# Near-attention software pipeline: one more stage between the sigmoid products and the transposes, with later loading of V

A Trainium2 kernel in Tile, reviewed for correctness before it was run.

## The reference

~~~python
import math
import jax, jax.numpy as jnp
from jax import lax
import numpy as np
D_MODEL = 1024
BATCH = 1
SEQ = 2048
DEPTH = 1
D_MIX = D_MODEL
D_POOL = D_MIX // 2
D_ATTN = D_MIX - D_POOL
POOL_WINDOWS = (2, 4, 8, 16)
N_POOL_GROUPS = len(POOL_WINDOWS)
POOL_GROUP_DIM = D_POOL // N_POOL_GROUPS
HEAD_DIM = 64
N_HEADS = D_ATTN // HEAD_DIM
Q_BLOCK = 128
D_FF = 4 * D_MODEL
D_IN_PROJ = D_POOL + 3 * D_ATTN
EPS = 1e-6
kernel_name = "hymba_pool_stickbreak_block"
def rmsnorm(x, g):
    xf = x.astype(jnp.float32)
    r = lax.rsqrt(jnp.mean(xf * xf, axis=-1, keepdims=True) + EPS)
    return (xf * r * g.astype(jnp.float32)).astype(x.dtype)
def pool_mixer(u, pool_w, pool_scale):
    B, S, _ = u.shape
    ug = u.reshape(B, S, N_POOL_GROUPS, POOL_GROUP_DIM)
    pos = jnp.arange(S, dtype=jnp.int32)
    outs = []
    for g, w in enumerate(POOL_WINDOWS):
        xg = ug[:, :, g, :].astype(jnp.float32)
        cs = jnp.cumsum(xg, axis=1)
        cs_lag = jnp.pad(cs, ((0, 0), (w, 0), (0, 0)))[:, :S]
        count = jnp.minimum(pos + 1, w).astype(jnp.float32)[None, :, None]
        mean = (cs - cs_lag) / count
        outs.append(mean - xg)
    pooled = jnp.stack(outs, axis=2)
    mapped = jnp.einsum('bsgc,gcd->bsgd', pooled, pool_w.astype(jnp.float32))
    y = mapped.reshape(B, S, D_POOL) * pool_scale.astype(jnp.float32)
    return y.astype(u.dtype)
def stick_breaking_attention(q, k, v):
    B, H, S, Dh = q.shape
    scale = 1.0 / math.sqrt(Dh)
    n_blocks = S // Q_BLOCK
    outs = []
    for i in range(n_blocks):
        q0, end = i * Q_BLOCK, (i + 1) * Q_BLOCK
        qb = q[:, :, q0:end]
        kb = k[:, :, :end]
        vb = v[:, :, :end]
        z = jnp.einsum('bhqd,bhkd->bhqk', qb, kb).astype(jnp.float32) * scale
        t_idx = q0 + jnp.arange(Q_BLOCK, dtype=jnp.int32)
        s_idx = jnp.arange(end, dtype=jnp.int32)
        mask = s_idx[None, :] < t_idx[:, None]
        log1m = jnp.where(mask, jax.nn.log_sigmoid(-z), 0.0)
        tail = lax.cumsum(log1m, axis=3, reverse=True) - log1m
        log_a = jax.nn.log_sigmoid(z) + tail
        a = jnp.where(mask, jnp.exp(log_a), 0.0)
        ob = jnp.einsum('bhqk,bhkd->bhqd', a, vb.astype(jnp.float32))
        outs.append(ob)
    o = jnp.concatenate(outs, axis=2)
    return o.astype(q.dtype)
def setup_inputs(seed: int = 0) -> dict:
    key = jax.random.key(seed)
    ks = jax.random.split(key, 12)
    f32 = jnp.float32
    x = jax.random.normal(ks[0], (BATCH, SEQ, D_MODEL), f32)
    norm1_g = 1.0 + 0.02 * jax.random.normal(ks[1], (D_MODEL,), f32)
    w_in = jax.random.normal(ks[2], (D_MODEL, D_IN_PROJ), f32) * D_MODEL ** -0.5
    pool_w = jax.random.normal(ks[3], (N_POOL_GROUPS, POOL_GROUP_DIM, POOL_GROUP_DIM), f32) * POOL_GROUP_DIM ** -0.5
    pool_scale = 0.5 + 0.02 * jax.random.normal(ks[4], (D_POOL,), f32)
    pool_out_g = 1.0 + 0.02 * jax.random.normal(ks[5], (D_POOL,), f32)
    attn_out_g = 1.0 + 0.02 * jax.random.normal(ks[6], (D_ATTN,), f32)
    w_out = jax.random.normal(ks[7], (D_MIX, D_MODEL), f32) * D_MIX ** -0.5
    norm2_g = 1.0 + 0.02 * jax.random.normal(ks[8], (D_MODEL,), f32)
    w_up = jax.random.normal(ks[9], (D_MODEL, D_FF), f32) * D_MODEL ** -0.5
    w_down = jax.random.normal(ks[10], (D_FF, D_MODEL), f32) * D_FF ** -0.5
    final_g = 1.0 + 0.02 * jax.random.normal(ks[11], (D_MODEL,), f32)
    return {"x": x, "norm1_g": norm1_g, "w_in": w_in, "pool_w": pool_w,
            "pool_scale": pool_scale, "pool_out_g": pool_out_g, "attn_out_g": attn_out_g,
            "w_out": w_out, "norm2_g": norm2_g, "w_up": w_up, "w_down": w_down,
            "final_g": final_g}
def reference(x, norm1_g, w_in, pool_w, pool_scale, pool_out_g, attn_out_g,
              w_out, norm2_g, w_up, w_down, final_g):
    B, S, _ = x.shape
    h = x
    for _ in range(DEPTH):
        hn = rmsnorm(h, norm1_g)
        proj = jnp.einsum('bsd,de->bse', hn, w_in)
        u_pool = proj[..., :D_POOL]
        q = proj[..., D_POOL:D_POOL + D_ATTN]
        k = proj[..., D_POOL + D_ATTN:D_POOL + 2 * D_ATTN]
        v = proj[..., D_POOL + 2 * D_ATTN:]
        to_heads = lambda t: t.reshape(B, S, N_HEADS, HEAD_DIM).transpose(0, 2, 1, 3)
        y_pool = pool_mixer(u_pool, pool_w, pool_scale)
        o = stick_breaking_attention(to_heads(q), to_heads(k), to_heads(v))
        y_attn = o.transpose(0, 2, 1, 3).reshape(B, S, D_ATTN)
        mixed = jnp.concatenate([rmsnorm(y_pool, pool_out_g),
                                 rmsnorm(y_attn, attn_out_g)], axis=-1)
        h = h + jnp.einsum('bse,ed->bsd', mixed, w_out)
        hn2 = rmsnorm(h, norm2_g)
        up = jnp.einsum('bsd,df->bsf', hn2, w_up)
        act = jnp.square(jax.nn.relu(up))
        h = h + jnp.einsum('bsf,fd->bsd', act, w_down)
    return rmsnorm(h, final_g)
_drawn_inputs = setup_inputs
def setup_inputs(seed=0):
    import zlib
    import numpy as np
    out = dict(_drawn_inputs(seed))
    spreads = {}
    factors = {'norm1_g': 3.139,
     'pool_scale': 2.688,
     'pool_out_g': 17.772,
     'attn_out_g': 17.814,
     'norm2_g': 10.589,
     'final_g': 7.978}
    for name, (base, spread) in spreads.items():
        noise = np.random.default_rng([zlib.crc32(name.encode()), seed]).standard_normal(out[name].shape)
        drawn = base * np.exp(spread * noise) if base else spread * noise
        out[name] = __import__('jax').numpy.asarray(drawn.astype(out[name].dtype))
    for name, factor in factors.items():
        out[name] = (out[name] * factor).astype(out[name].dtype)
    return out
~~~

## The kernel before

This version passed the check below.

Parts that the change does not touch are left out, as marked.

~~~python
from contextlib import ExitStack, nullcontext
import concourse.bass as bass
import concourse.tile as tile
from concourse import mybir
from concourse._compat import with_exitstack
from concourse.masks import make_identity
F32 = mybir.dt.float32
F32R = mybir.dt.float32r
BF16 = mybir.dt.bfloat16
I32 = mybir.dt.int32
AF = mybir.ActivationFunctionType
ALU = mybir.AluOpType
P = 128
S = 2048
D = 1024
T = 512
NT = S // T
KD = D // P
H = 8
DH = 64
NF = 4 * D // P
FB = 4
G = 4
WAHEAD = 5
TB = T // P
WARM = 9
SCRATCH = 2048
WINDOWS = (2, 4, 8, 16)
PAD = 15
EPS = 1e-6
RATIO_FRONT = (0.3, 0.4, 0.15, 0.4, 0.4, 0.3)
RATIO_TAIL = 0.6
SR = 3
LB = 4
UA = 4
LA = 5
DA = 2
POOL, EARLY, FIRST = (0, 1, 2, 3), (4, 8, 12, 5, 9, 13), (4, 8, 5, 9, 12, 13)
@with_exitstack
def hymba_block(ctx: ExitStack, tc: tile.TileContext, xT, gains, w_in, pool_w, w_out, w_up, w_down, out):
    nc = tc.nc
    PS = bass.MemoryType.PSUM
    pool = lambda name, bufs, **kw: ctx.enter_context(tc.tile_pool(name=name, bufs=bufs, **kw))
    const = pool("const", 1)
    vp = pool("vp", 2)
    dram = pool("dram", 1, space=bass.MemoryType.DRAM)
    wp = hpb = hpa = pa = bigp = x0p = ntp = tmp = att = psd = psx = psz = pst = pso = olp = accp = acc2p = acc3p = None
    def open_pools(scope):
        nonlocal hpb, wp, tmp, ntp, psd, psx, psz, pst, pso
        fpool = lambda name, bufs, **kw: scope.enter_context(tc.tile_pool(name=name, bufs=bufs, **kw))
# ... lines 51 to 59 left out
    def open_big(scope):
        nonlocal hpa, bigp
        hpa = scope.enter_context(tc.tile_pool(name="hpa", bufs=KD))
        bigp = scope.enter_context(tc.tile_pool(name="bigp", bufs=1))
    def open_att(scope):
        nonlocal att
        att = scope.enter_context(tc.tile_pool(name="att", bufs=2, side="right"))
    def open_out(scope):
        nonlocal accp, olp
        fpool = lambda name, bufs, **kw: scope.enter_context(tc.tile_pool(name=name, bufs=bufs, reuse_waits="tile", **kw))
        accp, olp = fpool("accp", 1), fpool("olp", 2)
    def open_last(scope, last_scope):
        nonlocal acc2p, acc3p
        fpool = lambda name, bufs, to: to.enter_context(tc.tile_pool(name=name, bufs=bufs, side="right", reuse_waits="tile"))
# ... lines 74 to 77 left out
    zero = ntp.tile([P, T], F32, tag="nt", name="zero")
    nc.vector.memset(zero, 0.0)
    ident = const.tile([P, P], F32, name="ident")
    make_identity(nc, ident)
    identr = const.tile([P, P], F32R, name="identr")
    nc.vector.tensor_copy(identr, ident)
    const.tile([P, P // 2], F32, name="gap")
    later_keys = const.tile([P, 2, 2, P], mybir.dt.int8, name="later_keys")
# ... lines 86 to 91 left out
    for n in (D, D // 2):
        inv[n] = const.tile([P, 1], F32, name=f"inv{n}")
        nc.vector.memset(inv[n], 1.0 / n)
    recip = const.tile([P, PAD], F32, name="recip")
    for i in range(PAD):
        nc.vector.memset(recip[:, i:i + 1], 1.0 / (i + 1))
    gt = const.tile([P, 36], F32, name="gains")
    g1, g2, gf, gp, ga, gs = (gt[:, a:b] for a, b in ((0, 8), (8, 16), (16, 24), (24, 28), (28, 32), (32, 36)))
    ones = const.tile([P, 1], F32, name="ones")
    nc.vector.memset(ones, 1.0)
    left = [const.tile([P, TB, H], F32, name=f"left{j}") for j in range(NT)]
    zall = const.tile([P, NT], F32, name="zall")
    zeros = const.tile([1, 1], I32, name="zeros")
    rlast = const.tile([P, 2, T], F32, name="rlast")
    sslast = const.tile([P, T], F32, name="sslast")
    yrlast = const.tile([P, 2, 2, TB], F32R, name="yrlast")
    carry = const.tile([P, len(WINDOWS), PAD], F32, name="carry")
    nc.vector.memset(carry, 0.0)
    qs = [[dram.tile([P, T], F32R, name=f"qs{h}_{j}") for j in range(NT)] for h in range(H)]
    ks = [[dram.tile([P, T], F32R, name=f"ks{h}_{j}") for j in range(NT)] for h in range(H)]
    vs = [[dram.tile([P, T], F32R, name=f"vs{h}_{j}") for j in range(NT)] for h in range(H)]
    os_ = [dram.tile([H // 2, P, T], F32, name=f"os{j}") for j in range(NT)]
    mx = [[dram.tile([P, 2, T], F32R, name=f"mx{j}_{k}") for k in range(KD)] for j in range(NT)]
    hs = [dram.tile([KD, P, T], F32, name=f"hs{j}") for j in range(NT)]
    su = [[[dram.tile([P, 2, T], F32, name=f"su{q}_{i}_{c}") for c in range(2)] for i in range(7)] for q in range(2)]
    sd = [[[dram.tile([P, 2, T], F32, name=f"sd{q}_{i}_{c}") for c in range(8)] for i in range(7)] for q in range(2)]
    sdi = {i: [[dram.tile([P, 2, T], F32, name=f"sdi{i}_{n}_{c}") for c in range(4)] for n in range(4)] for i in (1, 2, 3, 5)}
    wi = {i: {n: [dram.tile([P, 4, 256], F32, name=f"wi{i}_{n}_{c}") for c in range(2)]
              for n in ("P5", "P6", "P7", "P4")} for i in (1, 2, 3, 5)}
    td = [[dram.tile([P, 4, 256], F32, name=f"td{i}_{c}") for c in range(8)] for i in range(3)]
# ... lines 122 to 131 left out
    def load_raw(i):
        while len(raws) <= min(i, len(wlist) - 1):
            raw = wp.tile([P, 2, G, P], F32, tag="raw", name="raw")
            last_load[0] = nc.sync.dma_start(raw, wlist[len(raws)].rearrange("p (x k) c -> p x k c", x=2))
            raws.append(raw)
    def weights(first, n):
        for i in range(len(grans), min(first + WAHEAD, 2 * len(wlist))):
            load_raw(i // 2)
            hl = wp.tile([P, 2, G, P], F32R, tag="hl", name="hl", align_bytes=256, bufs=WAHEAD)
# ... lines 141 to 144 left out
    def products(ps, hls, acts, half_behind=None):
        n = len(acts)
        for k, (hi, lo) in enumerate(acts):
            hl, c = hls[k // G], k % G
# ... lines 149 to 154 left out
    def add_square(ss, c, first):
        if first:
            nc.scalar.activation(ss, c, AF.Square)
        else:
            sq = ntp.tile([P, T], F32, tag="nt", name="sq")
            nc.scalar.activation(sq, c, AF.Square)
            nc.vector.tensor_tensor(ss, ss, sq, ALU.add)
    def sum_tile():
        return tmp.tile([P, T], F32, tag="ss", name="ss", bufs=2)
# ... lines 164 to 168 left out
    def mean_squares(parts, n, where=None, tag="px"):
        pm = (where or psx).tile([P, T], F32, tag=tag, name="pm")
        for c in range(TB):
            for i, ss in enumerate(parts):
                marks["pm"] = nc.tensor.matmul(pm[:, c:c + 1], ss[:, c * P:(c + 1) * P], inv[n],
                                               start=(i == 0), stop=(i == len(parts) - 1))
        return pm[:, 0:TB]
    def inv_root(pm, eng):
        v, w = vp.tile([P, 3 * TB], F32, tag="v", name="v"), pm.shape[-1]
# ... lines 178 to 197 left out
    def inv_rms(ss, n, r=None, eng=None, early=False):
        eng = eng or nc.gpsimd
        with tc.high_priority():
            y = inv_root(mean_squares([ss], n, psz if early else None, "pz" if early else "px"), eng)
            yr = tmp.tile([P, 2, TB], F32R, tag="yr", name="yr")
# ... lines 203 to 208 left out
    def to_all(yr, r, where, tag):
        with tc.high_priority():
            pr = where.tile([P, T], F32, tag=tag, name="pr")
# ... lines 212 to 214 left out
            if r is None:
                r = tmp.tile([P, T], F32, tag="r", name="r", bufs=2)
# ... lines 217 to 224 left out
    def rms(chunks):
        return inv_rms(sum_squares(chunks), len(chunks) * P)
    def normed(n, chunk_of, g, make, r, keep=None):
        res = []
        def chunk(i):
            t = ntp.tile([P, T], F32, tag="nt", name="nt")
# ... lines 231 to 238 left out
    def make_h(j):
        return (hpb if j % 2 else hpa).tile([P, 2, T], F32R, tag="h", name="h", align_bytes=256)
    def make_st():
        return pa.tile([P, 2, T], F32R, tag="st", name="mix", align_bytes=256, bufs=3)
    pw = []
    def pool_weights():
        raw = pa.tile([P, PAD + T], F32, tag="s", name="pw_raw")[:, 0:4 * P].rearrange("p (g c) -> p g c", g=4)
        nc.sync.dma_start(raw, pool_w)
        pw.append(pa.tile([P, 2, 4, P], F32R, name="pw", bufs=1))
# ... lines 248 to 256 left out
    def load_x(j, pool):
        xt = st[j]["x"] = pool.tile([P, KD, T], F32, tag="big", name="xt")
# ... lines 259 to 261 left out
    def start():
        xt = st[0]["x"] = x0p.tile([P, KD, T], F32, tag="big", name="xt")
        for _ in range(2):
            raws.append(wp.tile([P, 2, G, P], F32, tag="raw", name="raw"))
# ... lines 266 to 278 left out
        pz = psx.tile([P, T], F32, tag="px", name="pzero")
        for i in range(WARM):
            nc.tensor.matmul(pz, zb[:, 0:P], zb[:, 0:T], start=True, stop=True)
    def root_tile():
        return pa.tile([P, T], F32, tag="r1", name="r1")
# ... lines 284 to 306 left out
    def dense(j, key, w, evac, behind=None, half_behind=None):
        where, tag = spare.pop(0) if j == 0 and key == "h" and spare else (psd, "pd")
        ps = where.tile([P, T], F32, tag=tag, name="pd")
# ... lines 310 to 312 left out
    def pool_group(j, g, ps):
        w = WINDOWS[g]
        if g == 0:
            st[j]["y"] = pa.tile([P, 4, T], F32, tag="yb", name="yb", bufs=1)
        u = pa.tile([P, PAD + T], F32, tag="u", name="u")
# ... lines 318 to 324 left out
        while lag < w:
            nxt = pa.tile([P, PAD + T], F32, tag="s", name="s")
# ... lines 327 to 329 left out
        pl = pa.tile([P, T], F32, tag="ev", name="pl")
# ... lines 331 to 334 left out
        d = pa.tile([P, 2, T], F32R, tag="st", name="pls", align_bytes=256, bufs=3)
        split((d[:, 0], d[:, 1]), pl)
        pp = psx.tile([P, T], F32, tag="px", name="pp")
# ... lines 338 to 345 left out
    def norm_parts(j, part, g, at, make=None):
# ... lines 347 to 351 left out
        where = lambda: olp.tile([P, T], F32, tag="ra", name="ra", bufs=1) if make else None
# ... lines 353 to 356 left out
    def keep_qk(j, c, dst, ps):
        d = pa.tile([P, 2, T], F32R, tag="st", name="qk", align_bytes=256, bufs=3)
        if j == 0:
            t = pa.tile([P, T], F32, tag="ev", name="qkr")
# ... lines 361 to 368 left out
    def keep_v(j, c, ps):
        vf = pa.tile([P, T], F32, tag="ev", name="vf")
# ... lines 371 to 374 left out
        pt = psx.tile([P, TB, 2, DH], F32, tag="px", name="ptv")
        for b in range(TB):
            nc.tensor.transpose(pt[:, b], vf[:, b * P:(b + 1) * P], ident)
        vt = pa.tile([P, 2, TB, 2, DH], F32R, tag="st", name="vt", align_bytes=256, bufs=3)
# ... lines 379 to 383 left out
    def in_proj(j, c, again=False):
# ... lines 385 to 388 left out
        elif c < 12:
            evac = lambda ps: keep_qk(j, c % 4, qs if c < 8 else ks, ps)
        else:
            evac = lambda ps: keep_v(j, c - 12, ps)
# ... lines 393 to 395 left out
        def emit_two(w):
            ps = [psd.tile([P, T], F32, tag="pd", name="pd") for _ in range(2)]
# ... lines 398 to 403 left out
            for i in range(2):
                done[:] = [done[1], pending[i](ps[i])]
        if n is not None and len(pending) < 2:
            pending.append(evac)
            if len(pending) == 2:
                step(4, emit_two)
            return
        step(2, emit, again)
    def pace(n):
        state["pieces"] = n
    def attend(j, h2):
        begun[j] = begun.get(j, 0) + 1
        end = begun[j] == H // 2
        note(lambda: todo.extend([near(j, h2)] + [near_end(j)] * end))
    def drained(j):
        while j not in finished:
            state["due"] = 0.0
            advance(0.1)
    def front(q):
# ... lines 423 to 432 left out
        for i, c in enumerate((EARLY if q else FIRST) + POOL):
            if q == 0 and i == 2:
                note(lambda: load_x(b, x0p))
            if q == 0 and i == 4:
                note(lambda: (norm1_rms(b), catch_up(len(later)), norm1(b)))
            if q == 0 and i == 8:
                note(lambda: (catch_up(len(later)), to_att(), load_x(b + 1, bigp)))
                attend(a, 0)
                attend(a, 1)
            in_proj(a, c)
            if q and i in (2, 5):
                attend(a, i // 3)
        note(lambda: (catch_up(len(later)), pool_norm(a)))
        rate(1)
        for h2 in (2, 3):
            note(lambda h2=h2: (norm1_rms(2) if h2 == 2 else None) if q == 0 else attn_norm(0) if h2 == 2 else None)
            for c in range(4 + h2, 16, 4):
                in_proj(a, c)
                in_proj(b, c, True)
            attend(a, h2)
            attend(b, h2)
        note(lambda: (catch_up(len(later)), (load_acc(0), load_mix(0, KD), attn_norm(1)) if q else norm1(b + 1), pace(1)))
        rate(2)
        for i, c in enumerate(EARLY + POOL if q else POOL + EARLY):
            if q == 0 and i == 4:
                note(lambda: pool_norm(b))
            if q == 0 and i == 6:
                note(lambda: pace(2))
            if q and i == len(EARLY):
                note(lambda: (catch_up(len(later)), pace(1)))
            in_proj(b, c)
            if i in ((2, 5) if q else (6, 9)):
                attend(b, i // 3 % 2 if q else i // 9)
        note(lambda: (catch_up(len(later)), (pool_norm(b), catch_up(len(later))) if q else None))
    def load_mix(j, n):
        st[j]["m"] = []
        for k in range(n):
            d = make_h(j)
            nc.sync.dma_start(d.bitcast(F32), mx[j][k].bitcast(F32))
            st[j]["m"].append((d[:, 0], d[:, 1]))
    def load_acc(j):
        acc = st[j]["acc"] = (bigp, accp, acc2p, acc3p)[j].tile([P, KD, T], F32, tag="big", name="acc")
        for k in range(0, KD, 2):
            nc.sync.dma_start(acc[:, k:k + 2], xT[j, :, k:k + 2])
    def tail(first):
        def root(j):
            if not (first and j < 2):
                drained(j)
                st[j]["todo"] = attn_norm(j, lambda: make_h(j))
        def mixes(j):
            load_mix(j, KD if first and j < 2 else 4)
            if "todo" in st[j]:
                st[j]["amix"] = st[j].pop("todo")()
        def begin(j):
            catch_up(len(later))
            st[j]["m"] += st[j].pop("amix", [])
            if j > 0:
                norm2(j - 1)
            if j == 2:
                sums_first()
        if first:
            note(to_out)
        else:
            note(lambda: (root(0), mixes(0), load_acc(0)))
        for j in range(NT):
            if j == 2 and first:
                note(to_last)
            note(lambda j=j: begin(j))
            for c in range(KD):
                if c == 0 and j == 0 and not first:
                    note(lambda: root(1))
                if c == 0 and j + 1 < NT:
                    note(lambda j=j: mixes(j + 1))
                if c == (2 if j == 0 else 4) and j + 2 < NT:
                    note(lambda j=j: root(j + 2))
                if c == 0 and j == 2:
                    note(lambda j=j: load_acc(j))
                if c == 4 and j in (0, 2):
                    note(lambda j=j: load_acc(j + 1))
                if c == 3 and j == NT - 1:
                    note(begin_ffn)
                wlist.append(w_out[c])
                step(2, lambda w, j=j, c=c: dense(j, "m", w, lambda ps: add_acc(j, c, ps)))
    def load_q(j, h):
        qa = att.tile([P, T], F32R, tag="qa", name="qa")
        qb = att.tile([P, T], F32R, tag="qb", name="qb")
        src = qs[h][j].bitcast(F32)
        nc.sync.dma_start(qa.bitcast(F32), src)
        nc.sync.dma_start(qb[0:DH].bitcast(F32), src[DH:P])
        nc.sync.dma_start(qb[DH:P].bitcast(F32), src[0:DH])
        return qa, qb
    def logits(pz, qa, qb, b, k, first=True, last=True):
        qsl = slice(b * P, (b + 1) * P)
        nc.tensor.matmul(pz, qa[:, qsl], k, start=first, stop=False, skip_group_check=not (first and last))
        nc.tensor.matmul(pz, qb[:, qsl], k, start=False, stop=last, skip_group_check=not (first and last))
    def sigmoids(pz):
        n = pz.shape[-1]
        sh = att.tile([P, T], F32, tag="sh", name="sh")
        nc.scalar.activation(sh[:, T - n:], pz, AF.Sigmoid, scale=-0.125)
        sg = att.tile([P, T], F32, tag="sg", name="sg", bufs=3)
        nc.scalar.activation(sg[:, T - n:], pz, AF.Sigmoid, scale=0.125)
        return sh, sg
    def products_left(out_, x, first):
        nc.vector.tensor_tensor_scan(out_[:, ::-1], x[:, ::-1], x[:, ::-1], first, op0=ALU.mult, op1=ALU.bypass)
    def halves_sum(dst, po, e):
        me, other = slice(e * DH, (e + 1) * DH), slice((1 - e) * DH, (2 - e) * DH)
        nc.scalar.activation(dst[me], po[other], AF.Copy)
        nc.vector.tensor_tensor(dst[me], dst[me], po[me], ALU.add)
    def near_unit(j, h, p, t):
        c0 = P if j == 0 and p == 0 else 0
        pz = psz.tile([P, T], F32, tag="pz", name="pz")
        pc = att.tile([P, T + 4], F32, tag="pc", name="pc")
        for i in range(2):
            b, lo = 2 * p + i, c0 if i == 0 else 0
            logits(pz[:, i * 256 + lo:(i + 1) * 256], t["qa"], t["qb"], b, t["kw"][:, b * P + lo:(b + 2) * P], i == 0, i == 1)
        sh, sg = sigmoids(pz[:, c0:])
        own = sg.rearrange("p (i n) -> p i n", i=2)[:, :, P:]
        nc.gpsimd.affine_select(out=own, in_=own, pattern=[[0, 2], [-1, P]], base=0,
                                channel_multiplier=1, compare_op=ALU.is_gt, fill=0.0)
        nc.vector.tensor_tensor_scan(pc[:, c0:T][:, ::-1], sh[:, c0:][:, ::-1], later_keys[:, c0:][:, ::-1], 1.0,
                                     op0=ALU.mult, op1=ALU.max)
        if c0:
            for lo, hi in ((c0, 255), (256, 511)):
                nc.vector.tensor_tensor(sg[:, lo:hi], sg[:, lo:hi], pc[:, lo + 1:hi + 1], ALU.mult)
        else:
            sg2 = sg.rearrange("p (i n) -> p i n", i=2)
            pc2 = pc[:, 0:T].rearrange("p (i n) -> p i n", i=2)
            nc.vector.tensor_tensor(sg2[:, :, 0:255], sg2[:, :, 0:255], pc2[:, :, 1:256], ALU.mult)
            nc.gpsimd.tensor_copy(left[j][:, 2 * p:2 * p + 2, h], pc2[:, :, 0])
        yield
        pt = pst.tile([P, T], F32, tag="pt", name="pta")
        for x in range(c0 // P, TB):
            nc.tensor.transpose(pt[:, x * P:(x + 1) * P], sg[:, x * P:(x + 1) * P], ident)
        at = att.tile([P, 2, T], F32R, tag="at", name="at")
        split((at[:, 0, c0:], at[:, 1, c0:]), pt[:, c0:])
        yield
        if p == 0:
            t["po"] = pso.tile([P, T], F32, tag="po", name="po")
        po, vw = t["po"], t["vw"]
        both, own, prev = (P, 3 * P, 1, 0), (3 * P, T, 2, P), (0, P, 0, 0)
        av = [(both, 0), (own, 0), (own, 1), (both, 1)] + ([] if c0 else [(prev, 0), (prev, 1)])
        for n, ((lo, hi, v, to), x) in enumerate(av):
            m = DH if x else P
            nc.tensor.matmul(po[0:m, p * 256 + to:p * 256 + to + hi - lo], vw[:, 2 * p + v, 0:m], at[:, x, lo:hi],
                             start=(p == 0 and n == 0), skip_group_check=True, stop=(p == 1 and n == len(av) - 1))
        if p == 1:
            if h % 2 == 0:
                t["ot"] = ots[j, h // 2] = att.tile([P, T], F32, tag="ot", name="ot", bufs=1)
            halves_sum(ots[j, h // 2], po, h % 2)
            if h % 2:
                nc.sync.dma_start(os_[j][h // 2], ots.pop((j, h // 2)))
        yield
    ots, stages = {}, []
    def turn_stages():
        for unit in stages:
            next(unit)
        del stages[:len(stages) - 2]
    def near(j, h2):
        def load(h):
            t = {}
            t["qa"], t["qb"] = load_q(j, h)
            t["kw"] = kw = att.tile([P, P + T], F32R, tag="k", name="kw")
            t["vw"] = vw = att.tile([P, TB + 1, P], F32R, tag="vv", name="vw")
            if j > 0:
                nc.sync.dma_start(kw[:, 0:P].bitcast(F32), ks[h][j - 1][:, T - P:].bitcast(F32))
                nc.sync.dma_start(vw[:, 0].bitcast(F32), vs[h][j - 1][:, T - P:].bitcast(F32))
            nc.sync.dma_start(kw[:, P:].bitcast(F32), ks[h][j].bitcast(F32))
            nc.sync.dma_start(vw[:, 1:].rearrange("p b d -> p (b d)").bitcast(F32), vs[h][j].bitcast(F32))
            return t
        t = load(2 * h2)
        for e in range(2):
            for p in range(2):
                stages.append(near_unit(j, 2 * h2 + e, p, t))
                turn_stages()
                if p == 0:
                    t2 = load(2 * h2 + 1) if e == 0 else None
                yield 0.27
            t = t2
    def near_end(j):
        while stages:
            for unit in stages:
                next(unit)
            stages.pop(0)
            yield 0.0
        first = 2 if j == 0 else 0
        zero = att.tile([P, TB - first, H], F32, tag="zero", name="zero", bufs=1)
        nc.vector.tensor_scalar(zero, left[j][:, first:], 0.0, 1.0, op0=ALU.is_equal, op1=ALU.mult)
        nc.vector.tensor_reduce(zall[:, j:j + 1], zero.rearrange("p b h -> p (b h)"), axis=mybir.AxisListType.X,
                                op=ALU.add)
        if j == NT - 1:
            pn = psx.tile([P, T], F32, tag="px", name="pn")
            nc.tensor.matmul(pn[0:1, 0:NT], ones, zall, start=True, stop=True)
            zn = att.tile([1, 1], F32, tag="zn", name="zn", bufs=1)
            nc.vector.tensor_reduce(zn, pn[0:1, 0:NT], axis=mybir.AxisListType.X, op=ALU.add)
            nc.vector.tensor_copy(zeros, zn)
        finished.add(j)
        yield 0.0
    def far(j):
        first = 2 if j == 0 else 0
        for h in range(H):
            qa, qb = load_q(j, h)
            c = att.tile([P, TB], F32, tag="c", name="c", bufs=1)
            nc.vector.tensor_copy(c[:, first:], left[j][:, first:, h])
            po = pso.tile([P, T], F32, tag="po", name="pfar")
            begun = False
            for g in range(j, -1, -1):
                kt = att.tile([P, P + T], F32R, tag="k", name="kf")
                nc.sync.dma_start(kt[:, 0:T].bitcast(F32), ks[h][g].bitcast(F32))
                vt = att.tile([P, TB + 1, P], F32R, tag="vv", name="vf")
                nc.sync.dma_start(vt[:, 0:TB].rearrange("p b d -> p (b d)").bitcast(F32), vs[h][g].bitcast(F32))
                for b in range(TB):
                    n = min(max(4 * (j - g) + b - 1, 0), TB) * P
                    if not n:
                        continue
                    pz = psz.tile([P, T], F32, tag="pz", name="pzf")
                    logits(pz[:, T - n:], qa, qb, b, kt[:, 0:n])
                    sh, sg = sigmoids(pz[:, T - n:])
                    pc = att.tile([P, T + 4], F32, tag="pc", name="pcf")
                    nc.vector.tensor_copy(pc[:, T:T + 1], c[:, b:b + 1])
                    products_left(pc[:, T - n:T], sh[:, T - n:], pc[:, T:T + 1])
                    nc.vector.tensor_tensor(sg[:, T - n:], sg[:, T - n:], pc[:, T - n + 1:T + 1], ALU.mult)
                    nc.vector.tensor_copy(c[:, b:b + 1], pc[:, T - n:T - n + 1])
                    pt = pst.tile([P, T], F32, tag="pt", name="ptf")
                    for x in range(T - n, T, P):
                        nc.tensor.transpose(pt[:, x:x + P], sg[:, x:x + P], ident)
                    at = att.tile([P, 2, T], F32R, tag="at", name="atf")
                    split((at[:, 0, T - n:], at[:, 1, T - n:]), pt[:, T - n:])
                    for s in range(n // P):
                        for x in range(2):
                            lo = T - n + s * P
                            nc.tensor.matmul(po[:, b * P:(b + 1) * P], vt[:, s], at[:, x, lo:lo + P],
                                             start=not begun, skip_group_check=True,
                                             stop=(g == 0 and b == TB - 1 and s == n // P - 1 and x == 1))
                            begun = True
            e, f0 = h % 2, first * P
            me = slice(e * DH, (e + 1) * DH)
            ot = att.tile([P, T], F32, tag="ot", name="otf", bufs=1)
            halves_sum(ot[:, f0:], po[:, f0:], e)
            on = att.tile([P, T], F32, tag="sh", name="onear")
            nc.sync.dma_start(on[me, f0:], os_[j][h // 2][me, f0:])
            nc.vector.tensor_tensor(ot[me, f0:], ot[me, f0:], on[me, f0:], ALU.add)
            nc.sync.dma_start(os_[j][h // 2][me, f0:], ot[me, f0:])
    def attn_norm(j, make=None):
        part = {}
        def load():
            if make:
                ol = [olp.tile([P, 2, T], F32, tag="ol", name="ol") for _ in range(2)]
            else:
                y = pa.tile([P, 4, T], F32, tag="yb", name="yb", bufs=1)
                ol = [y[:, 0:2], y[:, 2:4]]
            for i in range(2):
                nc.sync.dma_start(ol[i], os_[j][2 * i:2 * i + 2].rearrange("c p t -> p c t"))
            part.update({k: ol[k // 2][:, k % 2] for k in range(4)})
        if make:
            load()
        else:
            drained(j)
            later.append(load)
        return norm_parts(j, lambda k: part[k], ga, 4, make)
    def square_of(j, key, c, first):
        if first:
            st[j][key] = sslast if j == NT - 1 else sum_tile()
        add_square(st[j][key], c, first)
    def add_acc(j, c, ps):
        acc = st[j]["acc"][:, c]
        took = nc.vector.tensor_tensor(acc, ps, acc, ALU.add)
        nc.sync.dma_start(hs[j][c], acc)
        later.append(lambda: square_of(j, "sh", acc, c == 0))
        return took
# ... lines 702 to 716 left out
    PAIRS = ((0, 1), (3, 2))
    def sums_first():
        a, b = (st[j]["acc"] for j in PAIRS[0])
        def sums(c):
            lo, hi = slice(2 * c, 2 * c + 2), slice(4 + 2 * c, 6 + 2 * c)
            s1 = olp.tile([P, 2, T], F32, tag="sm", name="s1")
            nc.vector.tensor_tensor(s1, b[:, lo], b[:, hi], ALU.add)
            nc.vector.tensor_tensor(b[:, lo], a[:, lo], b[:, lo], ALU.subtract)
            s2 = olp.tile([P, 2, T], F32, tag="sm", name="s2")
# ... lines 726 to 731 left out
    def up(pools, more):
        saps, hlp, rba, rtp, srp = pools
        NM = NF // 2
# ... lines 735 to 737 left out
        def inner_row(m, i):
            if m < NM // 2:
                t = srp.tile([P, 2, T], F32, tag="sr", name="hr") if i != S3 else None
                halves[i, "rows"] = [t[:, x] if t is not None else avp.tile([P, T], F32, tag="av", name="hr")
# ... lines 742 to 772 left out
        def load(q, m):
# ... lines 774 to 776 left out
            raw[q, m] = (rbb if m >= NM // 2 else rba).tile([P, 4, G, P], F32, tag="rb", name="rb")
            nc.sync.dma_start(raw[q, m], w_up[m])
        def add_weights(q, m):
            b, t = raw[q, m], rtp.tile([P, 4, G, P], F32, tag="rt", name="rt")
# ... lines 781 to 785 left out
        def make_weights(g):
# ... lines 787 to 790 left out
            hl = hlp.tile([P, 2, G, P], F32R, tag="hw", name="hw", align_bytes=256)
            split((hl[:, 0], hl[:, 1]), (sums if which else raw)[q, m][:, i])
            ops[g] = hl
        def make_left(q, s):
            i, parts = what[s][0], []
            for c in range(2):
                r = srp.tile([P, 2, T], F32, tag="sr", name="sr")
                nc.sync.dma_start(r, su[q][i][c])
                t = saps[order.index(s)].tile([P, 2, 2, T], F32R, tag="sa", name="sa", align_bytes=256)
# ... lines 800 to 803 left out
        def sums_second(n, part):
            c, k = n // 2, n % 2
            new = lambda name: avp.tile([P, T], F32, tag="av", name=name)
# ... lines 807 to 838 left out
        def weights_first():
            for i, one, two, keep in ((S1, 1, 0, 0), (S3, 3, 1, 2)):
                for k in range(4):
                    b = {}
                    for x, y in ((0, 0), (0, 1), (1, 1), (1, 0)):
                        b[x, y], t = (avp.tile([P, 2, 256], F32, tag="av", name=n) for n in ("t1", "b11"))
                        nc.sync.dma_start(t, half(w_down[two, k + 4 * x], y))
                        nc.sync.dma_start(b[x, y], half(w_down[one, k + 4 * x], y))
                        yield
                        nc.vector.tensor_tensor(b[x, y], b[x, y], t, ALU.subtract)
                        if i == S1 or (x, y) != (0, 1):
# ... lines 850 to 855 left out
        def post(q, m, s):
            k = keep.setdefault((q, m), {})
            x, y, z = (ps.get((q, m, b)) for b in "XYZ")
            new = lambda name: avp.tile([P, T], F32, tag="av", name=name)
# ... lines 860 to 869 left out
            def copy(name):
                k[name] = pup.tile([P, T], F32, tag=name, name=name)
# ... lines 872 to 920 left out
        for s in order[2:LB]:
            make_left(0, s)
        yield
        rbb, pup, avp, psu = more()
        load(*cols[1])
        first_weights = weights_first()
        lefts = [(g, q, s) for g, (q, m, s) in enumerate(slots) if (q, m) in ((0, 0), (1, NM // 2 - 1)) and not (q == 0 and s in order[:LB])]
        for g, (q, m, s) in enumerate(slots):
# ... lines 929 to 940 left out
            if first:
                ps[q, m, bank] = psu.tile([P, T], F32, tag=bank, name="p" + bank)
# ... lines 943 to 951 left out
            elif g in (6, 10):
                pr, i = psu.tile([P, T], F32, tag="R", name="pr"), g // 10
                spread(pr, yrlast[:, i])
                nc.scalar.activation(rlast[:, i], pr, AF.Copy)
            if g + UA < len(slots):
                make_weights(g + UA)
                q2, m2, s2 = slots[g + UA]
# ... lines 959 to 961 left out
    def down(pools):
        t8, s8, rs, rt, pupa, pup, rtx, rlp, tmp_, psb = pools
        SPLIT = {"P7": S3, "P4": A22, "P5": S1, "P2": A12}
        TURN = (3, 7, 2, 6, 1, 5, 0, 4)
# ... lines 966 to 974 left out
        def row(shape, kind, tag, **kw):
# ... lines 976 to 978 left out
            return (early if n < 2 or n % 5 < 2 else late_).tile(shape, kind, tag=tag, name=tag, **kw)
        def quarter(of, kp, x, y):
            t = rt.tile([P, 4, 256], F32, tag="wr", name="wq")
# ... lines 982 to 996 left out
        def blk(i, kk, where=None):
            t = (where or rt).tile([P, 4, 256], F32, tag="wr", name="wr")
# ... lines 999 to 1012 left out
        def make_inner(n, p, kk):
            i, kp = SPLIT[n], kk // 2
            if kk % 2 == 0:
                if p in wi[i]:
                    w = rt.tile([P, 4, 256], F32, tag="wr", name="wq")
# ... lines 1018 to 1020 left out
                t = made["inner"] = t8.tile([P, 2, 4, 256], F32R, tag="wd", name="wd", align_bytes=256)
# ... lines 1022 to 1029 left out
        def make(g):
# ... lines 1031 to 1054 left out
            t = t8.tile([P, 2, 4, 256], F32R, tag="wd", name="wd", align_bytes=256)
# ... lines 1056 to 1064 left out
        V = {}
        ps = {}
        CHAIN = {"P1": "p1", "P6": "u2"}
        BANKS = {"P4": {"Y": (6, 7), "Z": (2, 3), "X": (4, 5)}, "P5": {"Y": (0, 1), "Z": (2, 3), "X": (4, 5)},
                 "P7": {"Y": (0, 1), "Z": (2, 3), "X": (4, 5)},
                 "P2": {"Y": (4, 5), "Z": (6, 7), "X": (2, 3)}}
        WHERE = {"P1": ("Y", 0, 0), "P5": ("Z", 1, 1), "P6": ("Y", 0, 1), "P3": ("Z", 0, 1), "P7": ("Y", 1, 1),
                 "P2": ("X", 0, 0), "P4": ("Y", 1, 0)}
        def val(name, q):
            if (name, q) not in V:
                V[name, q] = (pupa if name == "p1" else pup).tile([P, 4, T], F32, tag="val", name=name)
# ... lines 1076 to 1121 left out
        def ss_tile():
            return tmp_.tile([P, T], F32, tag="ss", name="ss")
        def squares(ss, c, first):
            if first:
                nc.scalar.activation(ss, c, AF.Square)
            else:
                sq = tmp_.tile([P, T], F32, tag="sq", name="sq")
                nc.scalar.activation(sq, c, AF.Square)
                nc.vector.tensor_tensor(ss, ss, sq, ALU.add)
        def final(j, acc):
# ... lines 1132 to 1134 left out
            r = tmp_.tile([P, T], F32, tag="r", name="rf")
            finals.append((j, acc, ss, r))
        def final_root(j, acc, ss, r):
            y = inv_root(mean_squares([ss], D, psb, f"b{free}"), nc.gpsimd)
            yr = tmp_.tile([P, 2, TB], F32R, tag="yr", name="yr", bufs=3)
# ... lines 1140 to 1142 left out
        def final_put(j, acc, r, yr):
            pr = psb.tile([P, T], F32, tag=f"b{free + 1}", name="pr")
# ... lines 1145 to 1150 left out
        def bank(b):
            return psb.tile([P, T], F32, tag=f"b{b}", name=f"pb")
        def last_half(n, c):
            if not lastv:
                lastv["ss"] = tmp_.tile([P, T], F32, tag="ssl", name="ssl", bufs=1)
# ... lines 1156 to 1158 left out
        def last_turn():
            lastv["res"] = res = [rlp.tile([P, 2, 2, T], F32, tag="rl", name="res") for _ in range(2)]
            half = [bank(b) for b in range(4)]
            for n in range(4):
                t = tmp_.tile([P, T], F32, tag="sq", name="fs")
# ... lines 1164 to 1168 left out
        def last_steps(operands, j):
            dst = out[j].rearrange("k p t -> (k p t)").rearrange("(b t d) -> t b d", b=TB, d=D)
            ss, c12 = lastv["ss"], val("u2", 1)
            W = T // 2
# ... lines 1173 to 1192 left out
            for th in range(2):
                cols = slice(th * W, (th + 1) * W)
                for n in range(4):
# ... lines 1196 to 1205 left out
                    sq = tmp_.tile([P, W], F32, tag="sqh", name="sqh", bufs=2)
# ... lines 1207 to 1209 left out
                    t = tmp_.tile([P, W], F32, tag="fsh", name="fsh", bufs=3)
# ... lines 1211 to 1222 left out
        def lefts(g):
            return len(steps[g][3]) if steps[g][3] else 1
        def stationary(g):
            return 1 if steps[g][3] or steps[g][2] % 2 == 0 else 0
        def make_ahead(limit=len(steps)):
            while ahead[0] < limit and (ahead[1] + lefts(ahead[0]) <= 6 and ahead[2] + stationary(ahead[0]) <= 3):
                make(ahead[0])
# ... lines 1230 to 1238 left out
        for g, (n_, i, kk, qs_) in enumerate(steps):
# ... lines 1240 to 1261 left out
            make_ahead()
            while len(late) > (3 if n_ == "P1" else 0):
                with tc.issue_after(last[0].ins), tc.issue_after(last[1].ins):
                    late.pop(0)()
# ... lines 1266 to 1297 left out
    def run():
        for n, emit, again in prog:
            if n:
# ... lines 1301 to 1306 left out
                with ExitStack() as behind:
# ... lines 1308 to 1310 left out
                    emit(w)
                catch_up(min(len(later), max(state["pieces"], 2 if len(later) > 8 else 1)), True)
                advance((n / 2 if n != 2 else 0.5) * state["ratio"])
            else:
# ... lines 1315 to 1317 left out
    def begin_ffn():
        catch_up(len(later))
        for scope in (last_scope, out_scope, left_scope):
            scope.close()
        spool = lambda name, bufs, **kw: left_scope.enter_context(tc.tile_pool(name=name, bufs=bufs, reuse_waits="tile", **kw))
        sap = {}
        rtp, hlp = spool("rtp", 1), spool("hlp", UA + 2)
        spool("odd", 1).tile([P, 8], F32, name="odd")
# ... lines 1326 to 1334 left out
    def ffn():
        catch_up(len(later))
        front_scope.close()
        for _ in layer.pop():
            pass
        left_scope.close()
        with ExitStack() as scope:
            spool = lambda name, bufs, **kw: scope.enter_context(tc.tile_pool(name=name, bufs=bufs, reuse_waits="tile", **kw))
            rlp, pupa = spool("rlp", 2), spool("pupa", 2)
            spool("even", 1).tile([P, 2 * P // 4], F32, name="even")
# ... lines 1345 to 1361 left out
    pa = inner.enter_context(tc.tile_pool(name="pa", bufs=2))
    x0p = x0_scope.enter_context(tc.tile_pool(name="x0p", bufs=2, side="right"))
# ... lines 1364 to 1385 left out
_OUT = (1, S, D)
def kernel(**inputs):
# ... lines 1388 to 1411 left out
    args = [nc.dram_tensor(k, v.shape, _mybir.dt.from_np(v.dtype), kind="ExternalInput").ap()
            for k, v in arrays.items()]
    res = nc.dram_tensor("out_0_dram", (NT, KD, P, T), F32, kind="ExternalOutput").ap()
# ... lines 1415 to 1421 left out
~~~

## The change

The change deepens the pipeline of the near-window attention units, so that the TensorE transposes of a unit come two turns after its sigmoids and scan instead of one. This gives ScalarE and VectorE a full extra turn to finish `sg`. A second `yield` adds the empty stage, `turn_stages` is to keep three units in flight, and `sg` gets a fourth buffer to live through it. The V window is loaded by `load_v` after the turn, so that the two `vv` buffers still suffice although the value matmuls now run later.

~~~diff
--- before.py
+++ after.py
@@ -528,9 +528,9 @@
     def sigmoids(pz):
         n = pz.shape[-1]
         sh = att.tile([P, T], F32, tag="sh", name="sh")
         nc.scalar.activation(sh[:, T - n:], pz, AF.Sigmoid, scale=-0.125)
-        sg = att.tile([P, T], F32, tag="sg", name="sg", bufs=3)
+        sg = att.tile([P, T], F32, tag="sg", name="sg", bufs=4)
         nc.scalar.activation(sg[:, T - n:], pz, AF.Sigmoid, scale=0.125)
         return sh, sg
     def products_left(out_, x, first):
         nc.vector.tensor_tensor_scan(out_[:, ::-1], x[:, ::-1], x[:, ::-1], first, op0=ALU.mult, op1=ALU.bypass)
@@ -559,8 +559,9 @@
             pc2 = pc[:, 0:T].rearrange("p (i n) -> p i n", i=2)
             nc.vector.tensor_tensor(sg2[:, :, 0:255], sg2[:, :, 0:255], pc2[:, :, 1:256], ALU.mult)
             nc.gpsimd.tensor_copy(left[j][:, 2 * p:2 * p + 2, h], pc2[:, :, 0])
         yield
+        yield
         pt = pst.tile([P, T], F32, tag="pt", name="pta")
         for x in range(c0 // P, TB):
             nc.tensor.transpose(pt[:, x * P:(x + 1) * P], sg[:, x * P:(x + 1) * P], ident)
         at = att.tile([P, 2, T], F32R, tag="at", name="at")
@@ -585,27 +586,30 @@
     ots, stages = {}, []
     def turn_stages():
         for unit in stages:
             next(unit)
-        del stages[:len(stages) - 2]
+        del stages[:len(stages) - 3]
     def near(j, h2):
         def load(h):
             t = {}
             t["qa"], t["qb"] = load_q(j, h)
             t["kw"] = kw = att.tile([P, P + T], F32R, tag="k", name="kw")
+            if j > 0:
+                nc.sync.dma_start(kw[:, 0:P].bitcast(F32), ks[h][j - 1][:, T - P:].bitcast(F32))
+            nc.sync.dma_start(kw[:, P:].bitcast(F32), ks[h][j].bitcast(F32))
+            return t
+        def load_v(h, t):
             t["vw"] = vw = att.tile([P, TB + 1, P], F32R, tag="vv", name="vw")
             if j > 0:
-                nc.sync.dma_start(kw[:, 0:P].bitcast(F32), ks[h][j - 1][:, T - P:].bitcast(F32))
                 nc.sync.dma_start(vw[:, 0].bitcast(F32), vs[h][j - 1][:, T - P:].bitcast(F32))
-            nc.sync.dma_start(kw[:, P:].bitcast(F32), ks[h][j].bitcast(F32))
             nc.sync.dma_start(vw[:, 1:].rearrange("p b d -> p (b d)").bitcast(F32), vs[h][j].bitcast(F32))
-            return t
         t = load(2 * h2)
         for e in range(2):
             for p in range(2):
                 stages.append(near_unit(j, 2 * h2 + e, p, t))
                 turn_stages()
                 if p == 0:
+                    load_v(2 * h2 + e, t)
                     t2 = load(2 * h2 + 1) if e == 0 else None
                 yield 0.27
             t = t2
     def near_end(j):
~~~

## The check

The check is the build for the chip, then a run in the instruction-level simulator with its race detector on. The run must end, and the outputs must be finite and agree with the reference within bounds. The ways it can end:

A. it passes
B. a data race: two accesses to the same memory (SBUF, PSUM or DRAM) that nothing orders, a PSUM bank conflict among them
C. a semaphore race: a wait that different increments can meet, or an increment or clear that is not ordered with a wait and can change what the wait sees
D. deadlock or hang: instructions wait on each other for ever, whether the build finds the cycle, the simulator stops, or the run times out
E. NaN or inf turns up in an output or on the way
F. wrong values: finite, but they differ from the reference by more than the check allows
G. a read of memory that was never written or still holds another tile's data, or an access out of bounds
H. the build refuses the kernel: no space, an operand or instruction that the hardware rules do not allow, or a check of the builder such as low-precision accumulation
I. the chip stops the program with an error

## The review, before the run

**Stage bookkeeping (least trusted place).** A `near_unit` now has four segments:
- A: logits, sigmoids, scan and product.
- An empty segment.
- B: transposes and `split`.
- C: value matmuls, `halves_sum` and the store to `os_`.

A unit therefore needs four `next` calls. `turn_stages` advances every unit and then runs `del stages[:len(stages) - 3]`. By list length after the append:
- Length 1: `del stages[:-2]` on one element deletes nothing.
- Length 2: `del stages[:-1]` deletes element 0.
- Length 3 would give `[:0]` and length 4 would give `[:1]`, as intended, but neither length is ever reached.

Trip by trip:
- Turn 1: `[u0]`, and u0 does A.
- Turn 2: `[u0, u1]`. u0 does the empty segment and u1 does A, then u0 is removed.
- Turn 3: `[u1, u2]`. u1 does the empty segment and u2 does A, then u1 is removed.
- Every later turn repeats this.

The old `- 2` was safe by the same arithmetic. Length 1 gave `[:-1]`, which is empty on one element, and length 2 gave `[:0]`. Only the new constant meets a negative stop that removes something.

`near_end` does not repair it. It finds one unit with A done, calls `next` once (the empty segment) and pops it. Dropped generators are closed silently, so Python raises nothing. Segments B and C are never emitted for any head, pair or `j`.

**`os_` (DRAM).** On the near path its only writer is `nc.sync.dma_start(os_[j][h // 2], ots.pop((j, h // 2)))` in segment C, which is now never traced. `attn_norm` still emits `nc.sync.dma_start(ol[i], os_[j][2 * i:2 * i + 2].rearrange("c p t -> p c t"))`. This happens for j = 0 and 1 in `front(1)` and for j = 2 and 3 in `tail`. These loads read DRAM tiles that nothing has written. `far` also writes `os_`, but it first reads the same unwritten rows into `on`. In the simulator such bytes are NaN and would flow into the attention RMS norm, unless the load itself is stopped. The earliest description of the fault is a read of memory never written. Whether it is reported as that, as a NaN, or as a builder complaint about a tile without a first write is the remaining doubt.

**`finished` and `drained`.** `finished.add(j)` still runs in `near_end`, so `drained(j)` ends and the norm proceeds as if the output existed.

**`left`, `zall`, `zeros`.** `left` is written from segment A, which still runs for every unit, and `zall` and `zeros` are written in `near_end`, which still runs too. The choice of the far path is unaffected.

**`sg` with four buffers.** Under the intended schedule a tile lives from A to B two turns later, so three are live and four suffice. The cost is 2 KiB more per partition in `att`. The rest of that pool comes to roughly 42 KiB. The remaining room cannot be read from the excerpt, so a space refusal is possible.

**`vv` with two buffers.** With units u0 to u4, the turn at u4 would run C of u1, the last reader of the first head's V. `load_v` for the third head follows that turn, so two buffers are enough. `t["vw"]` exists well before C, which is three turns after A. Safe as designed.

**`kw`, `qa`, `qb`.** They are read only in segment A, and the loads keep their order relative to those reads. Safe.

**PSUM `pz`, `pt`, `po`.** `pz` is consumed within A by `sigmoids`. `pt` and `po` are not reached on the near path. The matmul flags are unchanged. Safe.

**Ordering and semaphores.** Tile derives every dependency, and no manual semaphore is touched. A race is unlikely.

**Numerics.** No formula changes. Finite but wrong values would require the unwritten DRAM to read as finite data, which the NaN fill prevents.

Chances: A 2%, B 1%, C 1%, D 5%, E 24%, F 4%, G 50%, H 12%, I 1%.

Forecast: G

## The result

The version produced NaN or inf.

~~~text
NonfiniteError: os0_244 has 131072 nan elements, 100%
~~~

## The repair

A later version passed the same check. Against the failing version:

~~~diff
--- before.py
+++ after.py
@@ -581,19 +581,19 @@
                 t["ot"] = ots[j, h // 2] = att.tile([P, T], F32, tag="ot", name="ot", bufs=1)
             halves_sum(ots[j, h // 2], po, h % 2)
             if h % 2:
                 nc.sync.dma_start(os_[j][h // 2], ots.pop((j, h // 2)))
         yield
     ots, stages = {}, []
     def turn_stages():
         for unit in stages:
             next(unit)
-        del stages[:len(stages) - 3]
+        del stages[:max(0, len(stages) - 3)]
     def near(j, h2):
         def load(h):
             t = {}
             t["qa"], t["qb"] = load_q(j, h)
             t["kw"] = kw = att.tile([P, P + T], F32R, tag="k", name="kw")
             if j > 0:
                 nc.sync.dma_start(kw[:, 0:P].bitcast(F32), ks[h][j - 1][:, T - P:].bitcast(F32))
             nc.sync.dma_start(kw[:, P:].bitcast(F32), ks[h][j].bitcast(F32))
             return t
~~~

## Why

**The fault.** The change adds a second `yield` to `near_unit`, so each unit now needs four `next` calls. Call the segments A (logits, sigmoids, scan, product), an empty one, B (transposes and `split`) and C (value matmuls, `halves_sum`, store). To keep units in flight longer, the retiring line in `turn_stages` became `del stages[:len(stages) - 3]`. In Python a negative stop in a slice counts from the end, so a short list can be cut instead of left alone.

Counting from an empty list:
- Turn 1: `[u0]`, length 1, stop -2. Nothing is deleted, and u0 has done A.
- Turn 2: `[u0, u1]`, length 2, stop -1. u0 has done A and the empty segment, u1 has done A, and u0 is deleted.
- Turn 3: `[u1, u2]`, length 2 again. u1 is deleted after two segments.

The list never reaches length 3, and every turn after the first retires a unit after two `next` calls. `near_end` finds one unit that has done A, calls `next` once, which runs the empty segment, and pops it. So no near unit reaches B or C.

The old `- 2` had the same form but did no harm. Length 1 gave stop -1, which selects nothing in a one-element list. Length 2 gave stop 0, and length 3 gave stop 1.

**How the message arises.** The only near-path write of `os_` is in C: `nc.sync.dma_start(os_[j][h // 2], ots.pop((j, h // 2)))`. It is never emitted. `near_end` still runs `finished.add(j)`, so `drained(j)` lets `attn_norm` go ahead.

`attn_norm` loads `os_[j][2 * i:2 * i + 2]`, which is 2 × 128 × 512 = 131072 elements. That is the count in `os0_244 has 131072 nan elements, 100%`, and `os0` is the tile named `os{j}` for j = 0. The whole tile holds 262144 elements, so the count fits one such half-tile load of `attn_norm` with nothing in it ever written. The reads of `os_` in `far` cover only 64 partitions of one slice, so they do not fit the count.

**The repair.** Its single line is `del stages[:max(0, len(stages) - 3)]`. Lengths 1, 2 and 3 now give stop 0 and delete nothing. Length 4 gives stop 1 and deletes the oldest unit, which has just had its fourth `next`, namely C.

At the end three units remain with 3, 2 and 1 segments done. `near_end` advances all of them and pops the oldest, three times, so each reaches four. Every unit then emits its transposes, value matmuls and its share of the output, and `os_` is stored before it is loaded. This removes the cause and does not silence the check.

The other parts of the change stand in the passing version untouched: `bufs=4` for `sg`, the second `yield` and the split of `load` and `load_v`. None of them is at fault.

**Not settled.** The message does not say which of the two half-tile loads (i = 0 or 1) was stopped. It does not say which call of `attn_norm` for j = 0 emitted it either, since the lines that order the front and tail programs are left out. The origin of the suffix `_244` is not shown.

## On a chip

It would do harm on a chip: the instructions that compute and store the near attention output are not in the program, so the attention norm would work on whatever bytes the DRAM tile happened to hold, and the results would be wrong. This rests on the code; no chip run is shown, and what those bytes would be is not known.

## The review in hindsight

The review found the cause. The deciding step was to run the slice by list length: "Length 2: `del stages[:-1]` deletes element 0", followed by the turn-by-turn count and the check that `near_end` calls `next` only once. It also named the right load, `attn_norm` reading `os_`, and noted that `finished.add(j)` lets it proceed.

It chose another letter, G, with E at 24%. The step that went wrong is resting the letter on "The earliest description of the fault is a read of memory never written." That takes the cause for the form in which the check reports it. The review itself wrote "In the simulator such bytes are NaN and would flow into the attention RMS norm", which already points to a nonfinite report, though the message names `os0` itself: the load was stopped before anything flowed into the norm.

The `dram` pool has `bufs=1` and each `os{j}` is a separately named tile, so in the code shown nothing suggested that the bytes belonged to an earlier tile. That left bytes never written, and for these F32 DRAM tiles the NaN fill that the review names made the NaN report the likelier form. Its doubt about space for the fourth `sg` buffer is closed by the repaired version, which keeps it and passes.

## What to carry to other kernels

When a software pipeline of generators is deepened, recount the retiring line for every list length from one up, not only for the steady state. A slice stop such as `len(x) - n` turns negative while the pipeline fills and can delete from a short list, even if a smaller `n` happened to be harmless. Count the `next` calls each unit gets, in the drain as well, against its `yield`s: a generator dropped early raises no error, and here the missing store showed up as NaN in its DRAM tile.
